# A change to a kernel

A Trainium2 kernel in raw Bass. Each change is traced through the code before it is run; then its result is given, and at the end why.

## The inputs

From the reference program:

~~~python
D_MODEL = 1024
BATCH = 1
SEQ = 512
DEPTH = 1
D_MIX = D_MODEL
D_ATTN = D_MIX // 2
D_LRU = D_MIX - D_ATTN
HEAD_DIM = 64
N_ATTN_HEADS = D_ATTN // HEAD_DIM
N_LRU_BLOCKS = 8
LRU_BLOCK = D_LRU // N_LRU_BLOCKS
CONV_WIDTH = 4
LRU_C = 8.0
Q_BLOCK = 128
N_GROUPS = 4
EXPERTS_PER_GROUP = 4
N_EXPERTS = N_GROUPS * EXPERTS_PER_GROUP
TOP_K_IN_GROUP = 2
D_EXPERT = D_MODEL // 2
LN_EPS = 1e-5
RMS_EPS = 1e-6
NEG_INF = -1e30
DEEPNORM_ALPHA = (2.0 * DEPTH) ** 0.25
DEEPNORM_BETA = (8.0 * DEPTH) ** -0.25
D_IN = 3 * D_ATTN + N_ATTN_HEADS + 2 * D_LRU
_first_inputs = first_inputs
_narrow_inputs = first_inputs
GRID_W = 64
CTX_LEN = 256
NA_HEADS = 8
NA_WIN_R = 8
NA_WIN_C = 16
GQA_HEADS = 8
GQA_KV_HEADS = 2
ROPE_THETA = 10000.0
N_EXPERTS_2 = 32
TOP_K = 4
D_FF = D_MODEL
SWIGLU_LIMIT = 7.0
SWIGLU_ALPHA = 1.702
EXPERT_BLOCK = 128
NORM_EPS = 1e-6
NA_WIDTH = NA_HEADS * HEAD_DIM
GQA_WIDTH = GQA_HEADS * HEAD_DIM
GQA_KV_WIDTH = GQA_KV_HEADS * HEAD_DIM
def setup_inputs(seed=0):
    out = dict(first_inputs(seed))
    for name, value in second_inputs(seed + 1).items():
        if name != "x":
            out[name + "_2"] = value
    return out
def setup_inputs(seed=0):
    import zlib
    import numpy as np
    out = dict(_drawn_inputs(seed))
    spreads = {}
    factors = {'ctx_2': 6.953,
     'c_ctx_2': 2.818,
     'b_mod_2': 8.0,
     'g_pre_mix_2': 8.0,
     'g_post_mix_2': 8.0,
     'g_pre_ffn_2': 8.0,
     'g_post_ffn_2': 28.038,
     'rpb_2': 51.382,
     'g_qnorm_2': 8.0,
     'g_knorm_2': 8.0,
     'b_router_2': 47.466,
     'b_gu_2': 43.319,
     'b_dn_2': 64.0}
    for name, (base, spread) in spreads.items():
        noise = np.random.default_rng([zlib.crc32(name.encode()), seed]).standard_normal(out[name].shape)
        drawn = base * np.exp(spread * noise) if base else spread * noise
        out[name] = __import__('jax').numpy.asarray(drawn.astype(out[name].dtype))
    for name, factor in factors.items():
        out[name] = (out[name] * factor).astype(out[name].dtype)
    return out
~~~

## The kernel

This version passes the check below. Parts that the changes do not touch are left out, as marked.

~~~python
from collections import namedtuple
from contextlib import ExitStack, contextmanager
import concourse.bass as bass
from concourse import mybir
F32 = mybir.dt.float32
F32R = mybir.dt.float32r
I32 = mybir.dt.int32
U32 = mybir.dt.uint32
ALU = mybir.AluOpType
ACT = mybir.ActivationFunctionType
AX = mybir.AxisListType
P = 128
D = 1024
KD = D // P
T = 512
TT = T // P
CTX = 256
TC = CTX // P
HD = 64
NH = 8
DA = 512
ALPHA = 2.0 ** 0.25
# ... lines 23 to 28 stand in the diff
def split3(eng, out, a, b, start, stop):
    eng.matmul(out, a[0], b[0], start=start, stop=False)
    eng.matmul(out, a[0], b[1], start=False, stop=False)
    return eng.matmul(out, a[1], b[0], start=False, stop=stop)
# ... lines 33 to 41 left out
    before = nc.snapshot_sems()
# ... lines 43 to 48 left out
def sems(nc, ctx, prefix, *names):
    return namedtuple("Semaphores", names)(*[nc.alloc_semaphore(name=f"{prefix}_{n}") for n in names])
def stream_sems(nc, ctx, prefix, k, used=None, after=None, offset=0, more_hi=()):
    s = Parts()
# ... lines 53 to 59 stand in the diff
    s.landed = [nc.alloc_semaphore(name=(f"{prefix}_landed{i}")) for i in range(SLOTS)]
    return s
def used_by(s, c, per=0, j=0):
    return s.after[c] if s.after is not None else per * j + (c + 1 + s.offset)
def load_chunk(sp, k, s, src, c, per=0, j=0):
    if per or c >= SLOTS:
        sp.wait_ge(s.chunk_used, used_by(s, c - SLOTS, per, j))
    dst = s.raw[c % SLOTS]
# ... lines 68 to 74 stand in the diff
    if whole:
        act.wait_ge(s.hi_made, per * j + c)
        act.sem_inc(s.hi_made, 1)
        return
    if per or c >= len(s.hi):
        act.wait_ge(s.chunk_used, used_by(s, c - len(s.hi), per, j))
    act.activation(s.hi[c % len(s.hi)], s.raw[c % SLOTS], ACT.Copy).then_inc(s.hi_made, 1)
def make_lo(dve, k, s, c, per=0, j=0, whole=False):
# ... lines 83 to 87 left out
    dve.tensor_tensor(s.lo[c % SLOTS], s.raw[c % SLOTS], s.hi[c % len(s.hi)].bitcast(F32),
                      ALU.subtract).then_inc(s.lo_made, 1)
def chunk_halves(pe, k, s, c, width, per=0, j=0):
    pe.wait_ge(s.lo_made, per * j + c + 1)
    hi = s.hi[c % len(s.hi)].rearrange("p (a b) -> p a b", b=width)
    lo = s.lo[c % SLOTS].rearrange("p (a b) -> p a b", b=width)
    return hi, lo
NBIAS = 6 * KD
COLUMNS = {}
def column_rows(a):
    rows = [("conv_w", a["conv_w"].rearrange("o w (j p) -> (o w j) p", p=P)),
            ("conv_b", a["conv_b"].rearrange("o (j p) -> (o j) p", p=P)),
            ("b_rg", a["b_rg"].rearrange("o (j p) -> (o j) p", p=P)),
            ("b_ig", a["b_ig"].rearrange("o (j p) -> (o j) p", p=P)),
            ("lam", a["lru_lambda"].rearrange("o (j p) -> (o j) p", p=P)),
            ("g_lru", a["g_lru"].rearrange("o (j p) -> (o j) p", p=P)),
# ... lines 104 to 110 left out
    for name, ap in rows:
        COLUMNS[name] = (at, ap.shape[0])
        at += ap.shape[0]
# ... lines 114 to 118 left out
    rows, nrows = column_rows(a)
# ... lines 120 to 124 left out
        block = ctx.enter_context(nc.Block())
        @block.sync
        def _(sp):
            for name, ap in rows:
                at, n = COLUMNS[name]
                sp.dma_start(row_tile[at:at + n, :], ap).then_inc(s.loaded, 16)
            for i, b in enumerate(("b_ada", "b_mod_2")):
                sp.dma_start(bias_tile[i * NBIAS:(i + 1) * NBIAS, :],
                             a[b].rearrange("o (j p) -> (o j) p", p=P)).then_inc(s.loaded, 16)
            sp.dma_start(k.x[:], a["x"].rearrange("o (t p) d -> p (o t) d", p=P)).then_inc(s.x_loaded, 16)
            sp.wait_ge(s.x_loaded, 16)
# ... lines 136 to 159 left out
        def _(pe):
            pe.wait_ge(s.loaded, 16 * (len(rows) + 2))
            pe.wait_ge(s.made, 1)
            pe.transpose(turned, row_tile, k.ident[0:nrows, 0:nrows])
            pe.transpose(bias_turned, bias_tile, k.ident[0:2 * NBIAS, 0:2 * NBIAS]).then_inc(s.turned, 1)
        @block.scalar
        def _(act):
            act.wait_ge(s.copied, 1)
            act.activation(k.silu[:], k.cols[:, COLUMNS["c1"][0]:COLUMNS["c1"][0] + 3 * KD],
                           ACT.Sigmoid).then_inc(s.sig, 1)
        @block.vector
        def _(dve):
            dve.wait_ge(s.turned, 1)
            dve.tensor_copy(k.bias_cols[:], bias_turned)
            dve.tensor_copy(k.cols[:], turned).then_inc(s.copied, 1)
            dve.wait_ge(s.copied, 1)
            dve.wait_ge(s.sig, 1)
            dve.tensor_tensor(k.silu[:], k.silu[:], k.cols[:, COLUMNS["c1"][0]:COLUMNS["c1"][0] + 3 * KD],
                              ALU.mult).then_inc(s.silu, 1)
NQ = 4
NACC = 4
class Modulation:
    def __init__(self, nc, ctx, name, jobs, acc, psum, slots, turns=1):
        self.jobs, self.acc, self.psum, self.slots = jobs, acc, psum, slots
        self.s = sems(nc, ctx, name, "used", "acc", "summed", "put", "stored", "chain")
        self.landed = [nc.alloc_semaphore(name=f"{name}_landed{i}") for i in range(len(slots))]
# ... lines 186 to 193 left out
        self.rows = sum(job[7] is not None for job in jobs)
# ... lines 195 to 197 left out
        for n, ((_, piece), w, _) in enumerate(self.pieces):
# ... lines 199 to 205 left out
    def accumulate(self, k, dve, u):
        for n, q, kk, i in self.steps[u * self.per:(u + 1) * self.per]:
# ... lines 208 to 211 left out
            scale = k.silu[:, KD * cond + 2 * q + kk:KD * cond + 2 * q + kk + 1]
# ... lines 213 to 262 left out
        block = ctx.enter_context(nc.Block())
        @block.sync
        def _(sp):
            m.load(sp)
        @block.vector
        def _(dve):
            m.accumulate(k, dve, 0)
            m.put(k, dve, range(len(jobs)))
        @block.tensor
        def _(pe):
            m.sum(k, pe, range(len(jobs)))
        @block.gpsimd
        def _(pool):
            m.store(pool)
def normalise(nc, k, name, src, ntt, width, dst, centre, eps, gain=None, bias=None, store=None, gate=None):
    halves = width // 512
    with stage(nc) as ctx:
        s = sems(nc, ctx, name, "rows", "chain", "ready", "root", "done", "stored")
# ... lines 281 to 286 left out
        block = ctx.enter_context(nc.Block())
        @block.sync
        def _(sp):
            if gain is not None:
                sp.dma_start(gain_t, gain.partition_broadcast(P)).then_inc(s.rows, 16)
            if bias is not None:
                sp.dma_start(bias_t, bias.partition_broadcast(P)).then_inc(s.rows, 16)
            if gate is not None:
                sp.dma_start(bias_t, gate.partition_broadcast(P)).then_inc(s.rows, 16)
            if store is not None:
                for t in range(ntt):
                    sp.wait_ge(s.done, t + 1)
                    sp.dma_start(store[t], dst[:, t, :]).then_inc(s.stored, 16)
                sp.wait_ge(s.stored, 16 * ntt)
        @block.vector
        def _(dve):
            link = chain(dve, s.chain)
            for t in range(ntt):
# ... lines 305 to 307 left out
            for t in range(ntt):
# ... lines 309 to 317 left out
            if gain is not None:
                dve.wait_ge(s.rows, 16 * (1 + (bias is not None) + (gate is not None)))
            out = src if gate is not None else dst
            if gate is not None:
                link(dve.tensor_tensor(gain_t, gain_t, bias_t, ALU.mult))
            if centre and gain is not None:
                for t in range(ntt):
# ... lines 325 to 328 left out
            for t in range(ntt):
# ... lines 330 to 335 left out
                elif gain is not None:
# ... lines 337 to 341 left out
                    if gate is not None:
# ... lines 343 to 345 left out
                    ins = dve.tensor_scalar(dst[:, t, :], src[:, t, :], rstd[:, t:t + 1], None, ALU.mult)
                ins.then_inc(s.done, 1)
        @block.scalar
# ... lines 349 to 360 stand in the diff
                if i >= 2:
                    pe.wait_ge(s.whole, i - 1)
                for t in range(ntt):
                    ins = pe.transpose(k.psum[:, i % 2, t * P:(t + 1) * P], src[:, t, i * P:(i + 1) * P], k.ident[:])
                ins.then_inc(s.turned, 1)
        @block.scalar
        def _(act):
            for i in range(nk):
                act.wait_ge(s.turned, i + 1)
                if plain is None and i >= 2:
                    act.wait_ge(s.lo, i - 1)
                out = plain[:, i, :] if plain is not None else whole[:, i % 2, :]
                bias = shift[:, i:i + 1] if shift is not None else 0.0
                if shift is not None:
                    ins = act.activation(out, k.psum[:, i % 2, 0:n], ACT.Identity, bias=bias, scale=scale[:, i:i + 1])
                elif scale is not None:
                    ins = act.activation(out, k.psum[:, i % 2, 0:n], ACT.Identity, scale=scale[:, i:i + 1])
                else:
                    ins = act.activation(out, k.psum[:, i % 2, 0:n], ACT.Copy)
                ins.then_inc(s.whole, 1)
                if plain is None:
                    act.wait_ge(s.whole, i + 1)
                    act.activation(hi[:, i, :], whole[:, i % 2, :], ACT.Copy).then_inc(s.hi, 1)
        @block.vector
        def _(dve):
            if plain is None:
                for i in range(nk):
# ... lines 388 to 394 stand in the diff
        for use in ch["uses"]:
            count = use["tokens"] // P if use["kind"] == "T" else ch["width"] // P
            outs += [(n, use, i) for i in range(count)]
    after = [sum(o[0] <= n for o in outs) for n in range(len(chunks))]
    stores = [m for m, (_, use, _) in enumerate(outs) if "store" in use]
    with stage(nc) as ctx:
# ... lines 401 to 406 stand in the diff
            @block.gpsimd
            def _(pool):
                mod.load(pool)
                mod.store(pool)
        @block.sync
        def _(sp):
            for n, ch in enumerate(chunks):
                if n == min(2, len(chunks) - 1):
                    for dst, src in loads:
# ... lines 416 to 422 stand in the diff
                    continue
                eng.wait_ge(s.multiplied, m + 1)
                if m in stores and stores.index(m) >= 4:
# ... lines 426 to 433 left out
        def _(act):
            link = chain(act, s.chain)
            for n in range(min(HI_SLOTS, len(chunks))):
                make_hi(act, k, ss, n)
            for n in range(len(chunks)):
                if not on_dve:
                    empty(act, link, n)
                if n + HI_SLOTS < len(chunks):
                    make_hi(act, k, ss, n + HI_SLOTS)
            for i in range(min(4, len(stores))):
                act.wait_ge(stored[i], 16 * len([x for x in range(len(stores)) if x % 4 == i]))
        @block.vector
        def _(dve):
            link = chain(dve, s.chain)
            for n in range(min(HI_SLOTS, len(chunks))):
                make_lo(dve, k, ss, n)
            if rows is not None or loads:
                dve.wait_ge(s.rows, 16 * (len(loads) + (rows is not None)))
            for n in range(len(chunks)):
                if on_dve:
                    empty(dve, link, n)
                if n + HI_SLOTS < len(chunks):
                    make_lo(dve, k, ss, n + HI_SLOTS)
                if mod is not None:
                    mod.put(k, dve, mod.ready(n - 3))
                    mod.accumulate(k, dve, n)
            if mod is not None:
                for n in range(len(chunks) - 3, len(chunks)):
                    mod.put(k, dve, mod.ready(n))
        @block.tensor
        def _(pe):
            current = None
            for m, (n, use, i) in enumerate(outs):
                ch = chunks[n]
                if n != current:
                    if mod is not None:
                        mod.sum(k, pe, mod.ready(n - 2))
                    w = chunk_halves(pe, k, ss, n, ch["width"])
# ... lines 472 to 474 left out
                nk = ch["src"].shape[1]
# ... lines 476 to 491 left out
def column_chunk(w, first, width=256):
    return w[:, first:first + width].rearrange("(k p) n -> p k n", p=P)
# ... lines 494 to 504 left out
def gates_and_lru(nc, k, a, u, z, cum, t1, t2, t3, t4, xb, gb, xc, r, ig, gl, out):
    NJ = DA // P
    HW = HD
    with stage(nc) as ctx:
# ... lines 509 to 518 left out
        block = ctx.enter_context(nc.Block())
        @block.gpsimd
        def _(pool):
            pool.memset(xb[:, :, 0:3], 0.0)
            pool.memset(w_r, 0.0)
            pool.memset(w_i, 0.0).then_inc(s.zeroed, 1)
        @block.sync
        def _(sp):
            first = 3 * DA
            sp.dma_start(w_f, a["w_in"][0, :, first:first + NH].rearrange("(k p) n -> p k n", p=P),
                         allow_slow_non_contiguous=True).then_inc(s.f_loaded, 16)
            sp.dma_start(b_f, a["b_f"].rearrange("o h -> h o")).then_inc(s.f_loaded, 16)
            sp.wait_ge(s.zeroed, 1)
            for w, t in (("w_rg", w_r), ("w_ig", w_i)):
                for half in range(2):
                    rows = slice(half * HW, (half + 1) * HW)
                    for j in range(NJ):
                        sp.dma_start(t[rows, j, rows], a[w][0, 2 * j + half]).then_inc(s.loaded, 16)
# ... lines 537 to 596 left out
        def _(pe):
            pe.wait_ge(s.split, 2)
            for kk in range(KD):
                ins = split3(pe, k.psum[0:NH, 0, :], (w_hi[:, kk, :], w_lo[:, kk, :]),
                             [x[:, kk, :] for x in u], kk == 0, kk == KD - 1)
            ins.then_inc(s.multiplied, 1)
            pe.wait_ge(s.loaded, 16 * 4 * NJ)
            pe.wait_ge(s.conv, 1)
            pe.wait_ge(s.biased, 1)
            for i, (w, j) in enumerate((w, j) for w in (w_r, w_i) for j in range(NJ)):
                pe.matmul(k.psum[:, i, :], w[:, j, :], xc[:, j, :], start=True, stop=True).then_inc(s.gates, 1)
        @block.scalar
        def _(act):
            act.wait_ge(s.multiplied, 1)
            act.wait_ge(s.f_loaded, 32)
            act.activation(z, k.psum[0:NH, 0, :], ACT.Identity, bias=b_f).then_inc(s.biased, 1)
            act.wait_ge(s.biased, 2)
            act.activation(t1, t1, ACT.Exp, scale=-1.0).then_inc(s.exp, 1)
            act.wait_ge(s.lam, 1)
            act.activation(e, e, ACT.Exp, scale=-1.0).then_inc(s.lam_exp, 1)
# ... lines 617 to 620 left out
            act.activation(flat(gl), flat(gl), ACT.Tanh, scale=0.7978845608028654).then_inc(s.tanh, 1)
# ... lines 622 to 624 left out
            for j in range(NJ):
                act.activation(xc[:, j, :], r[:, j, :], ACT.Tanh, scale=rate[:, j:j + 1]).then_inc(s.tanh_a, 1)
            act.wait_ge(s.tanh_a, NJ)
            for j in range(NJ):
                act.activation(r[:, j, :], r[:, j, :], ACT.Exp, scale=rate[:, j:j + 1]).then_inc(s.tanh_a, 1)
            act.wait_ge(s.variance, 1)
            act.activation(flat(xc), flat(gb), ACT.Sqrt).then_inc(s.root, 1)
def attention(nc, k, name, units, probs, turned, beside=None):
# ... lines 633 to 635 left out
    with stage(nc) as ctx:
# ... lines 637 to 644 left out
        block = ctx.enter_context(nc.Block())
        if m is not None:
            @block.sync
            def _(sp):
                m.load(sp)
            @block.gpsimd
            def _(pool):
                m.store(pool)
# ... lines 653 to 690 left out
        def _(dve):
            link = chain(dve, s.chain)
            def find_max(u):
                dve.wait_ge(s.scored, u + 1)
                if units[u]["bias"] is not None:
                    bias = units[u]["bias"]
                    part = logits[:, u % 2, 0:bias.shape[1]]
# ... lines 698 to 702 left out
            def scale(u):
# ... lines 704 to 711 left out
            for u in range(last + 4):
                if 1 <= u <= last + 1:
                    scale(u - 1)
# ... lines 715 to 723 left out
        def _(act):
# ... lines 725 to 734 left out
            def read_turned(u):
                if u >= 2:
                    act.wait_ge(s.mixed, u - 1)
                for i, (g0, g1) in enumerate(groups[u]):
# ... lines 739 to 741 left out
                                   k.psum[:, 4 + m % 2, 0:(g1 - g0) * P], ACT.Copy).then_inc(s.turned_read, 1)
            for u in range(last + 2):
                if u <= last:
# ... lines 745 to 755 stand in the diff
            flat = lambda t: t.rearrange("p j n -> p (j n)")
            for b, (whole, gain, _, _) in enumerate(branches):
                rstd = k.pair[:, b, :]
                dve.wait_ge(s.summed, b + 1)
                dve.tensor_scalar(rstd, k.psum[:, b, :], 1.0 / DA, 1e-6, ALU.mult, ALU.add).then_inc(s.mean, 1)
            for b, (whole, gain, _, _) in enumerate(branches):
# ... lines 762 to 767 left out
            for b, (whole, _, hi, lo) in enumerate(branches):
                dve.wait_ge(s.hi, b + 1)
                dve.tensor_tensor(flat(lo), flat(whole), flat(hi).bitcast(F32), ALU.subtract)
        @block.tensor
        def _(pe):
            for b in range(len(branches)):
                pe.wait_ge(s.squared, b + 1)
                for j in range(NJ):
                    ins = pe.matmul(k.psum[:, b, :], k.ones[:], squares[b][:, j, :], start=j == 0, stop=j == NJ - 1)
                ins.then_inc(s.summed, 1)
        @block.scalar
        def _(act):
            for b, (whole, _, _, _) in enumerate(branches):
                act.activation(squares[b].rearrange("p j n -> p (j n)"), whole.rearrange("p j n -> p (j n)"),
                               ACT.Square).then_inc(s.squared, 1)
            for b in range(len(branches)):
                act.wait_ge(s.mean, b + 1)
                act.activation(k.pair[:, b, :], k.pair[:, b, :], ACT.Sqrt).then_inc(s.root, 1)
            for b, (whole, _, hi, _) in enumerate(branches):
# ... lines 787 to 797 stand in the diff
                act.activation(flat(hi), flat(whole), ACT.Copy).then_inc(s.hi, 1)
        @block.vector
        def _(dve):
            for i, (whole, hi, lo) in enumerate(tiles):
                dve.wait_ge(s.hi, i + 1)
                dve.tensor_tensor(flat(lo), flat(whole), flat(hi).bitcast(F32), ALU.subtract)
def block_one_mixer(nc, k, a):
    w_1, w_2 = a["w_ada"], a["w_mod_2"]
    g_mix, g_ffn = col(k, "g_mix", 0, KD), col(k, "g_ffn", 0, KD)
    mod, gate = k.mod, k.gate_rows
    modulation(nc, k, "mod1", [(w_1, 0, 0, 0, "plain", mod["sh1"], None, None),
                               (w_1, 0, 1, 0, "plus one", mod["sc1"], None, None)])
    later = [[(w_1, 0, 2, 0, "plus one", mod["gt1"], None, gate[0:1, :]),
             (w_1, 0, 3, 0, "plain", mod["sh2"], None, gate[4:5, :]),
             (w_1, 0, 4, 0, "plus one", mod["sc2"], None, gate[5:6, :]),
             (w_1, 0, 5, 0, "plus one", mod["gt2"], None, gate[1:2, :])],
             [(w_2, 1, 0, 1, "plain", mod["sh1_2"], None, None),
             (w_2, 1, 0, 2, "plain", mod["shc"], None, None),
             (w_2, 1, 1, 1, "gain", mod["sc1_2"], g_mix, None),
             (w_2, 1, 1, 2, "gain", mod["scc"], g_mix, None),
             (w_2, 1, 2, 1, "plain", mod["gt1_2"], None, gate[2:3, :]),
             (w_2, 1, 3, 1, "plain", mod["sh2_2"], None, gate[6:7, :]),
             (w_2, 1, 4, 1, "gain", mod["sc2_2"], g_ffn, gate[7:8, :]),
             (w_2, 1, 5, 1, "plain", mod["gt2_2"], None, gate[3:4, :])]]
    arena = k.arena
    def beside_in(nc, ctx, turns):
        acc = [k.rows[:, 0, :], k.rows[:, 1, :], k.pair[:].rearrange("p a n -> p (a n)"), arena[:, 23060:23060 + D]]
        return Modulation(nc, ctx, "mod1b", later[0], acc, [k.psum[:, b, 0:KD] for b in (4, 5)],
                          [arena[:, CHUNK * i:CHUNK * (i + 1)] for i in range(2)], turns)
    def beside_attention(nc, ctx, turns):
        return Modulation(nc, ctx, "mod2", later[1], [arena[:, 4096 + D * i:4096 + D * (i + 1)] for i in range(NACC)],
                          [k.psum[:, b, 0:KD] for b in (1, 3)], [k.ring[:, i, :] for i in range(SLOTS)], turns)
    def area(first, n, cols, dtype=F32):
        t = (k.arena if dtype is F32 else k.arena_r)[:, first:first + n * cols]
        return t.rearrange("p (a b) -> p a b", a=n)
    xn = area(0, TT, D)
    u = (area(4096, KD, T, F32R), area(8192, KD, T, F32R))
    q, kf, v = area(12288, 4, T), area(14336, 4, T), area(16384, TT, DA)
# ... lines 836 to 842 stand in the diff
        return put
    def put_t(dst, c0):
        def put(act, link, psum, i):
# ... lines 846 to 859 stand in the diff
                  area(6144, 4, T), lru)
    probs, turned, o = area(0, 2, T), area(1024, 2, T), area(2048, 4, T)
    units = []
    for h in range(NH):
        rows, j = slice(HD * (h % 2), HD * (h % 2) + HD), h // 2
        for t in range(TT):
            n = (t + 1) * P
            units.append(dict(
# ... lines 868 to 870 left out
                bias=None, n=n, v=[v[:, g, h * HD:(h + 1) * HD] for g in range(t + 1)],
                out=o[rows, j, t * P:(t + 1) * P]))
    attention(nc, k, "at1", units, probs, turned.rearrange("p b (g n) -> p b g n", n=P), beside_attention)
# ... lines 874 to 880 stand in the diff
    def put(h):
        cols = slice(256 * h, 256 * (h + 1))
        def step(dve, link, psum, i):
            tmp = quarter(k, i)
            link(dve.tensor_tensor(tmp, psum[:, 0:256], gate[:, cols], ALU.mult))
            return dve.scalar_tensor_tensor(out=k.x[:, i, cols], in0=k.x[:, i, cols], scalar=ALPHA,
                                            in1=tmp, op0=ALU.mult, op1=ALU.add)
# ... lines 888 to 894 stand in the diff
    shape[axis] = n
    return ap.broadcast_to(shape)
def route(nc, k, name, u, routers, experts, top, groups):
    E, G = experts, groups
    W = E + G
    R = k.route
    NI = R.max_items + 1
    with stage(nc) as ctx:
# ... lines 903 to 905 left out
        def take(*shape):
            n = 1
            for x in shape:
# ... lines 909 to 911 left out
            if len(shape) == 1:
                return ap
            letters = "abcd"[:len(shape)]
            return ap.rearrange(f"p ({' '.join(letters)}) -> p {' '.join(letters)}",
                                **{x: y for x, y in zip(letters, shape)})
        w, bias, logits = take(KD, W), take(W), take(TT, W)
# ... lines 918 to 928 left out
        block = ctx.enter_context(nc.Block())
        @block.sync
        def _(sp):
            c = 0
            for ws, bs in routers:
                n = ws.shape[1]
                sp.dma_start(w[:, :, c:c + n], ws.rearrange("(k p) n -> p k n", p=P),
                             allow_slow_non_contiguous=True).then_inc(s.loaded, 16)
                sp.dma_start(bias[:, c:c + n], bs.partition_broadcast(P)).then_inc(s.loaded, 16)
                c += n
        @block.tensor
        def _(pe):
            pe.wait_ge(s.loaded, 32 * len(routers))
            for t in range(TT):
                for kk in range(KD):
# ... lines 944 to 960 left out
        def _(act):
            if G:
                act.wait_ge(s.gexp_in, 1)
                act.activation(g_shift, g_shift, ACT.Exp).then_inc(s.gexp, 1)
            act.wait_ge(s.wexp_in, 1)
            act.activation(shifted, shifted, ACT.Exp).then_inc(s.wexp, 1)
# ... lines 967 to 1058 left out
def experts(nc, k, name, m):
    R = k.route
# ... lines 1061 to 1071 left out
    def tiles(n, rounded=False):
# ... lines 1073 to 1077 left out
    gate, sig, prod = (take(512) for _ in range(3))
# ... lines 1079 to 1088 left out
    FIRST = SLOTS
    UP, YB, TB = 0, 4, 6
    with stage(nc) as ctx:
# ... lines 1092 to 1094 left out
        ss = stream_sems(nc, ctx, name, k, offset=FIRST, more_hi=more_hi)
        block = ctx.enter_context(nc.Block())
        PAIRS = (R.max_items - 1) // 2
        def chunks(j, groups, c0):
            return [(c0 + 2 * g + kh, g, kh) for g in range(len(groups)) for kh in range(2)]
        @block.sync
        def _(sp):
            if biased:
                for half in range(2):
                    for b, raw in zip(m.bias, bias_raw):
                        sp.dma_start(raw[32 * half:32 * half + b.shape[0], :], b).then_inc(s.bias, 16)
# ... lines 1106 to 1163 left out
        def _(pe):
# ... lines 1165 to 1181 left out
            def up(p, groups, c0, per, j, before=None):
                for c, g, kh in chunks(j, groups, c0):
# ... lines 1184 to 1198 left out
                    ins.then_inc(ss.chunk_used, 1)
            def down(j, c0, per, jj):
                pe.wait_ge(s.h_lo, jj)
                for q in range(nB):
# ... lines 1203 to 1217 left out
                    ins.then_inc(ss.chunk_used, 1)
# ... lines 1219 to 1247 left out
        def _(act):
# ... lines 1249 to 1260 left out
            def sigmoid(j, half, free=True):
                q = len(A) * j + half
                if m.swiglu:
# ... lines 1264 to 1266 left out
                    act.activation(sig, gate, ACT.Sigmoid, scale=1.702).then_inc(s.sig, 1)
# ... lines 1268 to 1284 left out
            for c in range(nA + nC):
# ... lines 1286 to 1288 left out
                if c == nA + 1 and not m.swiglu:
                    act.wait_ge(ss.chunk_used, FIRST + nA)
# ... lines 1291 to 1293 left out
            with act.Fori(0, PAIRS) as i:
                for p in (1, 2):
                    j = 2 * i + p
                    with act.If(j < n):
                        for l in range(PER):
# ... lines 1299 to 1304 left out
                            if l == nA + 2:
                                if m.swiglu:
                                    sigmoid(j, 0)
                                else:
                                    act.wait_ge(ss.chunk_used, PER * j + (FIRST - nB + nA))
                                    sigmoid(j, 0)
                        act.wait_ge(ss.chunk_used, PER * j + (FIRST + nA))
# ... lines 1312 to 1319 left out
            act.wait_ge(ss.chunk_used, PER * n + FIRST)
            put_y(n - 1)
        @block.vector
        def _(dve):
# ... lines 1324 to 1337 left out
            def clip(j, half, used):
                dve.wait_ge(ss.chunk_used, used + FIRST)
                q = 2 * j + half
                dve.tensor_scalar(gate, k.psum[:, UP + 2 * half, :], 7.0, None, ALU.min).then_inc(s.clipped, 1)
# ... lines 1342 to 1354 left out
            def silu_up(j, used):
                dve.wait_ge(ss.chunk_used, used + FIRST)
# ... lines 1357 to 1360 left out
            dve.sem_inc(ss.chunk_used, FIRST)
# ... lines 1362 to 1425 left out
def combine(nc, k, name, top, y, gate_dram=None):
    R = k.route
# ... lines 1428 to 1430 left out
    gate = k.rows[:, 0, :]
    with stage(nc) as ctx:
        s = sems(nc, ctx, name, "rows", "added", "chain")
        landed_y = [nc.alloc_semaphore(name=(f"{name}_y{i}")) for i in range(NB)]
        block = ctx.enter_context(nc.Block())
        @block.sync
        def _(sp):
            if gate_dram is not None:
                sp.dma_start(gate, gate_dram[0].partition_broadcast(P)).then_inc(s.rows, 16)
            for m in range(TT * top):
                t, r = m // top, m % top
                if m >= NB:
                    sp.wait_ge(s.added, m - NB + 1)
                sp.dma_start(got[:, m % NB, :], y[r * T + t * P:r * T + (t + 1) * P, :]).then_inc(landed_y[m % NB], 16)
# ... lines 1445 to 1465 left out
def moe_inputs(nc, k, name, centre, eps, scale, shift):
    xn = k.arena[:, 0:TT * D].rearrange("p (t d) -> p t d", t=TT)
# ... lines 1468 to 1497 left out
def load_tiles(nc, k, name, loads):
    with stage(nc) as ctx:
        s = sems(nc, ctx, name, "loaded")
        block = ctx.enter_context(nc.Block())
        @block.sync
        def _(sp):
            for dst, src in loads:
                sp.dma_start(dst, src).then_inc(s.loaded, 16)
            sp.wait_ge(s.loaded, 16 * len(loads))
def rotate_heads(nc, k, name, src, heads, ntt, n_rot, gain, scale, outs, scratch, tables):
    n = ntt * heads
    with stage(nc) as ctx:
# ... lines 1510 to 1512 left out
        squares = scratch[:, 64:64 + n * HD].rearrange("p (m d) -> p m d", d=HD)
        cos, sin = tables
        flat = src.rearrange("p t h d -> p (t h) d")
        block = ctx.enter_context(nc.Block())
        @block.sync
        def _(sp):
            sp.dma_start(g, gain.partition_broadcast(P)).then_inc(s.loaded, 16)
        @block.scalar
        def _(act):
            act.wait_ge(s.mean, 1)
            act.activation(rstd, mean, ACT.Sqrt).then_inc(s.root, 1)
# ... lines 1524 to 1554 left out
def neighbour_bias(nc, k, a, table, mask):
    size = NH * RPB_R * RPB_C
    zeros = k.small[0:1, 0:RPB_PAD]
    with stage(nc) as ctx:
        s = sems(nc, ctx, "nb", "zero", "padded", "chain", "masked", "reversed", "read")
        loaded = [nc.alloc_semaphore(name=f"nb_loaded{h}") for h in range(NH)]
        flip = k.pair[:, 0, 0:P]
        span = NDR * GRID_W // 2
        block = ctx.enter_context(nc.Block())
# ... lines 1564 to 1584 left out
        def _(sp):
            sp.wait_ge(s.zero, 1)
            pad = k.rpb_pad.rearrange("(o n) -> o n", o=1)
            sp.dma_start(pad[:, 0:RPB_PAD], zeros).then_inc(s.padded, 16)
            sp.dma_start(pad[:, RPB_PAD + size:], zeros).then_inc(s.padded, 16)
            sp.dma_start(pad[:, RPB_PAD:RPB_PAD + size], a["rpb_2"].rearrange("o h r c -> o (h r c)")).then_inc(s.padded, 16)
            sp.wait_ge(s.padded, 48)
            for h in range(NH):
                for half in range(2):
                    first = RPB_PAD + (h * RPB_R + 1 - half) * RPB_C + WIN_C - 1 - (GRID_W - 1)
                    src = bass.AP(k.rpb_pad.tensor, first, [[1, GRID_W], [RPB_C, NDR], [1, GRID_W]])
                    sp.dma_start(table[64 * (1 - half):64 * (1 - half) + 64, h], src).then_inc(loaded[h], 16)
        @block.tensor
        def _(pe):
            pe.wait_ge(s.masked, 1)
            flat = table.rearrange("p h j c -> p (h j c)")
            for m in range(2 * NH):
                if m % 2 == 0:
                    pe.wait_ge(loaded[m // 2], 32)
                if m >= 4:
                    pe.wait_ge(s.read, m - 3)
                pe.matmul(k.psum[:, m % 4, 0:span], flip, flat[:, m * span:(m + 1) * span],
                          start=True, stop=True).then_inc(s.reversed, 1)
        @block.vector
        def _(dve):
            flat = table.rearrange("p h j c -> p (h j) c")
            rows = NDR // 2
            for m in range(2 * NH):
                dve.wait_ge(s.reversed, m + 1)
                dve.tensor_tensor(flat[:, m * rows:(m + 1) * rows, :],
                                  k.psum[:, m % 4, 0:span].rearrange("p (j c) -> p j c", c=GRID_W),
                                  wide(mask, 1, rows), ALU.add).then_inc(s.read, 1)
def block_two_mixer(nc, k, a):
    def area(first, n, cols, dtype=F32):
        t = (k.arena if dtype is F32 else k.arena_r)[:, first:first + n * cols]
        return t.rearrange("p (a b) -> p a b", a=n)
    xn = area(0, TT, D)
    u = (area(4096, KD, T, F32R), area(8192, KD, T, F32R))
    normalise(nc, k, "n2", k.x, TT, D, xn, False, 1e-6)
    turn(nc, k, "t2", xn, TT, KD, k.mod["sc1_2"], k.mod["sh1_2"], *u)
    ctx_x, ctx_n = area(0, TC, D), area(2048, TC, D)
# ... lines 1626 to 1632 stand in the diff
    def use_f(dst, j0, first, uu, tokens, scale=1.0):
        return dict(kind="F", u=uu, tokens=tokens, put=lambda act, link, psum, i: act.activation(
            dst[:, j0 + i, first:first + tokens], psum[:, 0:tokens], ACT.Copy, scale=scale))
    def use_t(dst, t0, c0, uu, tokens):
        return dict(kind="T", u=uu, tokens=tokens, put=lambda act, link, psum, i: act.activation(
            dst[:, t0 + i, c0:c0 + 256], psum[:, 0:256], ACT.Copy))
    staged = [0]
    def use_gate(branch, c0):
# ... lines 1641 to 1643 left out
        return dict(kind="T", u=u, tokens=T, put=put,
                    store=lambda i: k.branch_gates[branch, i * P:(i + 1) * P, c0:c0 + 256])
    w = a["w_in_2"][0]
    at, chunks = 0, []
    for h in range(2):
        chunks.append((at + 256 * h, [use_f(ka, 2 * h, 0, u, T), use_f(ka, 2 * h, T, uc, CTX)]))
    at += DA
    for h in range(2):
        chunks.append((at + 256 * h, [use_t(va, 0, 256 * h, u, T), use_t(va, TT, 256 * h, uc, CTX)]))
    at += DA
    chunks.append((at, [use_t(kvb, 0, 0, u, T), use_t(kvb, TT, 0, uc, CTX)]))
    at += 2 * KV
    for h in range(2):
        chunks.append((at + 256 * h, [use_f(qa, 2 * h, 0, u, T, HD ** -0.5)]))
    at += DA
    for h in range(2):
        chunks.append((at + 256 * h, [use_t(qb, 0, 256 * h, u, T)]))
    at += DA
# ... lines 1662 to 1668 stand in the diff
    qr, kr = area(4608, TT, DA), area(6656, TT + TC, KV)
    scratch = k.arena[:, 7424:7424 + 4096]
    q_kv = qr.rearrange("p t (m g d) -> p t g m d", m=4, g=2)
    rotate_heads(nc, k, "rq", qb.rearrange("p t (h d) -> p t h d", d=HD), NH, TT, TT, a["g_qnorm_2"][0], HD ** -0.5,
                 [(4 * g, 4, lambda t, g=g: q_kv[:, t, g]) for g in range(2)], scratch, tables)
    kc = area(11520, TT + TC, KV)
    copy_tiles(nc, k, "kc", kc, kvb[:, :, 0:KV])
    rotate_heads(nc, k, "rk", kc.rearrange("p t (h d) -> p t h d", d=HD), 2, TT + TC, TT, a["g_knorm_2"][0], 1.0,
                 [(0, 2, lambda t: kr[:, t, :].rearrange("p (h d) -> p h d", d=HD))], scratch, tables)
    qbt, kbt = area(11520, 4, T), area(13568, 1, KEYS)
    turn(nc, k, "tq", qr, TT, 4, None, None, None, None, plain=qbt)
    turn(nc, k, "tk", kr[:, 0:TT], TT, 1, None, None, None, None, plain=kbt[:, :, 0:T])
    turn(nc, k, "tkc", kr[:, TT:], TC, 1, None, None, None, None, plain=kbt[:, :, T:])
    table = k.arena[:, 4096:4096 + NH * NDR * GRID_W].rearrange("p (h j c) -> p h j c", h=NH, j=NDR)
    neighbour_bias(nc, k, a, table, k.arena[:, 11264:11264 + GRID_W])
    oa, ob = area(14336, 4, T), area(4096, 4, T)
# ... lines 1685 to 1687 left out
    for h in range(NH):
        rows, j = slice(HD * (h % 2), HD * (h % 2) + HD), h // 2
        for t in range(TT):
            q = qa[rows, j, t * P:(t + 1) * P]
            first = NDR - GRID_H - 2 * t
            units.append(dict(
# ... lines 1694 to 1696 left out
                v=[va[:, g, h * HD:(h + 1) * HD] for g in range(TT + TC)], out=oa[rows, j, t * P:(t + 1) * P]))
    attention(nc, k, "na", units, probs, turned)
    units = []
    for h in range(NH):
        kv = h // 4
        rows = slice(HD * kv, HD * kv + HD)
        for t in range(TT):
            q = qbt[rows, h % 4, t * P:(t + 1) * P]
            units.append(dict(
                products=[(slice(0, T), q, kbt[rows, 0, 0:T], True, True),
                          (slice(T, KEYS), q, kbt[rows, 0, T:KEYS], True, True)],
                bias=None, n=KEYS, v=[kvb[:, g, KV + HD * kv:KV + HD * kv + HD] for g in range(TT + TC)],
                out=ob[HD * (h % 2):HD * (h % 2) + HD, h // 2, t * P:(t + 1) * P]))
# ... lines 1710 to 1716 stand in the diff
        def put(dve, link, psum, i):
            out = z[:, i, c0:c0 + 512]
            if branch == 0:
                return dve.tensor_tensor(out, psum, gates[0][:, i, c0:c0 + 512], ALU.mult)
            tmp = k.pair[:, i % 2, :]
            link(dve.tensor_tensor(tmp, psum, gates[1][:, i, c0:c0 + 512], ALU.mult))
            return dve.tensor_tensor(out, out, tmp, ALU.add)
# ... lines 1724 to 1736 stand in the diff
        block = ctx.enter_context(nc.Block())
        @block.vector
        def _(dve):
            dve.tensor_copy(dst, src)
def block_two_moe(nc, k, a, out):
# ... lines 1742 to 1751 left out
    f = k.arena[:, 0:TT * D].rearrange("p (t d) -> p t d", t=TT)
    normalise(nc, k, "n2f", f, TT, D, k.x, False, 1e-6, gain=a["g_post_ffn_2"][0], gate=k.gate_rows[3],
              store=[out[0, t * P:(t + 1) * P, :] for t in range(TT)])
def program(nc, a, out, stop=None, start=None):
    with ExitStack() as ctx:
        def sb(name, shape, dtype=F32):
            return ctx.enter_context(nc.sbuf_tensor("sb_" + name, shape, dtype))
        k = Parts()
        def sb_twice(name, shape):
            at = -(-nc.sbuf_base // 32) * 32
            return sb(name, shape), nc.alloc_sbuf_tensor_at(f"sb_{name}_r", shape, F32R, offset=at)
        k.ring, k.ring_lo = sb_twice("ring", [P, SLOTS, CHUNK])
        k.hi_ring = sb("hi_ring", [P, HI_SLOTS, CHUNK], F32R)
        k.x = sb("x", [P, TT, D])
        k.ident, k.ones, k.before, k.causal = (sb(n, [P, P]) for n in ("ident", "ones", "before", "causal"))
        k.neg_sel = sb("neg_sel", [NH, NH, P])
        k.iota, k.token, k.half_row = sb("iota", [P, P]), sb("token", [P, TT]), sb("half_row", [64, 1])
        k.rows = sb("rows", [P, 2, D])
        k.pair = sb("pair", [P, 2, 512])
        k.small = sb("small", [P, 128])
        k.small_hi, k.small_lo = (sb(n, [P, KD, NH], F32R) for n in ("small_hi", "small_lo"))
        k.cols = sb("cols", [P, column_rows(a)[1]])
        k.bias_cols = sb("bias_cols", [P, 2 * NBIAS])
        k.silu = sb("silu", [P, 3 * KD])
        names = ("sh1", "sc1", "gt1", "sh2", "sc2", "gt2", "shc", "scc", "sh1_2", "sc1_2", "gt1_2", "sh2_2", "sc2_2",
                 "gt2_2")
        mods = sb("mods", [P, len(names), KD])
        k.mod = {n: mods[:, i, :] for i, n in enumerate(names)}
# ... lines 1780 to 1789 left out
        k.gate_rows = nc.dram_tensor("gate_rows", (8, D), F32).ap()
# ... lines 1791 to 1815 left out
~~~

## The check

Each version is built for the chip and then run in the instruction-level simulator with its race detector on. The run must end, and the outputs must be finite and agree with the reference within bounds. A version can fail by a data race, a semaphore race, a deadlock, NaN or inf, wrong values, a read of memory that it has not written, or a refusal by the build. The simulator fills memory that was never written with NaN and refuses most reads of bytes that still belong to an earlier tile.

## Change 1, to the kernel above

~~~diff
--- before.py
+++ after.py
@@ -23,6 +23,7 @@
 NEG = -1e30
 SLOTS = 6
 HI_SLOTS = 3
+AHEAD = 2
 CHUNK = 2048
 ARENA = 24700
 ROUTE_AT = 8192
@@ -53,7 +54,7 @@
     s.hi_made = nc.alloc_semaphore(name=f"{prefix}_hi_made")
     s.lo_made = nc.alloc_semaphore(name=f"{prefix}_lo_made")
     s.chunk_used = used if used is not None else nc.alloc_semaphore(name=(f"{prefix}_chunk_used"))
-    s.after, s.offset = after, offset
+    s.after, s.offset, s.ahead = after, offset, 0
     s.raw = [k.ring[:, i, :] for i in range(SLOTS)]
     s.lo = [k.ring_lo[:, i, :] for i in range(SLOTS)]
     s.hi = [k.hi_ring[:, i, :] for i in range(HI_SLOTS)] + list(more_hi)
@@ -68,7 +69,20 @@
     if len(src.shape) == 3:
         dst = dst.rearrange("p (a b) -> p a b", a=src.shape[1])
     sp.dma_start(dst, src).then_inc(s.landed[c % SLOTS], 16)
+def load_ahead(nc, k, block, name, srcs):
+    if not srcs:
+        return
+    here = nc.alloc_semaphore(name=f"{name}_ahead")
+    @block.sync
+    def _(sp):
+        for i, src in enumerate(srcs):
+            sp.dma_start(k.ring[:, i, :].rearrange("p (a b) -> p a b", a=src.shape[1]), src).then_inc(here, 16)
+        sp.wait_ge(here, 16 * len(srcs))
 def landed(eng, s, c, per=0, j=0):
+    if 0 <= c < s.ahead:
+        return
+    if c % SLOTS < s.ahead:
+        c -= SLOTS
     eng.wait_ge(s.landed[c % SLOTS], (per // SLOTS) * 16 * j + 16 * (c // SLOTS + 1))
 def make_hi(act, k, s, c, per=0, j=0, whole=False):
     landed(act, s, c, per, j)
@@ -349,12 +363,13 @@
         def _(act):
             act.wait_ge(s.ready, 1)
             act.activation(rstd, inv, ACT.Sqrt).then_inc(s.root, 1)
-def turn(nc, k, name, src, ntt, nk, scale, shift, hi, lo, plain=None):
+def turn(nc, k, name, src, ntt, nk, scale, shift, hi, lo, plain=None, ahead=()):
     n = ntt * P
     with stage(nc) as ctx:
         s = sems(nc, ctx, name, "turned", "whole", "hi", "lo")
         whole = k.pair[:, :, 0:n]
         block = ctx.enter_context(nc.Block())
+        load_ahead(nc, k, block, name, ahead)
         @block.tensor
         def _(pe):
             for i in range(nk):
@@ -388,7 +403,7 @@
                     dve.wait_ge(s.hi, i + 1)
                     dve.tensor_tensor(lo[:, i, :], whole[:, i % 2, :], hi[:, i, :].bitcast(F32),
                                       ALU.subtract).then_inc(s.lo, 1)
-def project(nc, k, name, chunks, on_dve=False, rows=None, loads=(), beside=None):
+def project(nc, k, name, chunks, on_dve=False, rows=None, loads=(), beside=None, ahead=0):
     outs = []
     for n, ch in enumerate(chunks):
         ch["width"] = ch["src"].shape[2]
@@ -401,6 +416,7 @@
         s = sems(nc, ctx, name, "multiplied", "emptied", "chain", "rows")
         stored = [nc.alloc_semaphore(name=f"{name}_stored{i}") for i in range(4)] if stores else []
         ss = stream_sems(nc, ctx, name, k, used=s.multiplied, after=after)
+        ss.ahead = ahead
         mod = beside(nc, ctx, len(chunks)) if beside is not None else None
         block = ctx.enter_context(nc.Block())
         if mod is not None:
@@ -416,7 +432,8 @@
                         sp.dma_start(dst, src).then_inc(s.rows, 16)
                     if rows is not None:
                         sp.dma_start(rows[0], rows[1]).then_inc(s.rows, 16)
-                load_chunk(sp, k, ss, ch["src"], n)
+                if n >= ahead:
+                    load_chunk(sp, k, ss, ch["src"], n)
         def empty(eng, link, n):
             for m, (chunk, use, i) in enumerate(outs):
                 if chunk != n:
@@ -745,11 +762,12 @@
                     exp(u)
                 if u >= 1:
                     read_turned(u - 1)
-def norm_branches(nc, k, name, branches, squares):
+def norm_branches(nc, k, name, branches, squares, ahead=()):
     NJ = DA // P
     with stage(nc) as ctx:
         s = sems(nc, ctx, name, "squared", "summed", "chain", "mean", "root", "whole", "hi")
         block = ctx.enter_context(nc.Block())
+        load_ahead(nc, k, block, name, ahead)
         @block.vector
         def _(dve):
             link = chain(dve, s.chain)
@@ -787,11 +805,12 @@
                 act.wait_ge(s.whole, NJ * (b + 1))
                 act.activation(hi.rearrange("p j n -> p (j n)"), whole.rearrange("p j n -> p (j n)"),
                                ACT.Copy).then_inc(s.hi, 1)
-def split_tiles(nc, k, name, tiles):
+def split_tiles(nc, k, name, tiles, ahead=()):
     with stage(nc) as ctx:
         s = sems(nc, ctx, name, "hi")
         flat = lambda t: t.rearrange("p j n -> p (j n)")
         block = ctx.enter_context(nc.Block())
+        load_ahead(nc, k, block, name, ahead)
         @block.scalar
         def _(act):
             for whole, hi, _ in tiles:
@@ -836,7 +855,9 @@
     xb, gb = area(18432, 4, T + 3), area(20492, 4, T)
     cum = k.arena[0:NH, 22540:22540 + T]
     normalise(nc, k, "n1", k.x, TT, D, xn, True, 1e-5)
-    turn(nc, k, "t1", xn, TT, KD, k.mod["sc1"], k.mod["sh1"], *u)
+    gate0 = 3 * DA + NH
+    turn(nc, k, "t1", xn, TT, KD, k.mod["sc1"], k.mod["sh1"], *u,
+         ahead=[column_chunk(a["w_in"][0], gate0 + 256 * h) for h in range(AHEAD)])
     def put_f(dst, j0, offset=0, scale=1.0):
         def put(act, link, psum, i):
             return act.activation(dst[:, j0 + i, offset:offset + T], psum, ACT.Copy, scale=scale)
@@ -846,14 +867,13 @@
             return act.activation(dst[:, i, c0:c0 + 256], psum[:, 0:256], ACT.Copy)
         return put
     w = a["w_in"][0]
-    gate0 = 3 * DA + NH
     chunks = []
     for first, kind, put in ((gate0, "F", lambda h: put_f(xb, 2 * h, 3)), (gate0 + DA, "F", lambda h: put_f(gb, 2 * h)),
                              (0, "F", lambda h: put_f(q, 2 * h, scale=HD ** -0.5)), (DA, "F", lambda h: put_f(kf, 2 * h)),
                              (2 * DA, "T", lambda h: put_t(v, 256 * h))):
         for h in range(2):
             chunks.append(dict(src=column_chunk(w, first + 256 * h), uses=[dict(kind=kind, u=u, tokens=T, put=put(h))]))
-    project(nc, k, "in1", chunks, beside=beside_in)
+    project(nc, k, "in1", chunks, beside=beside_in, ahead=AHEAD)
     t = [k.pair[0:NH, i, :] for i in range(2)] + [k.arena[0:NH, 23060 + 512 * i:23060 + 512 * (i + 1)] for i in range(3)]
     lru = area(8192, 4, T)
     gates_and_lru(nc, k, a, u, t[0], cum, *t[1:], xb, gb, area(0, 4, T), area(2048, 4, T), area(4096, 4, T),
@@ -874,7 +894,8 @@
     mixed = (area(12288, KD, T, F32R), area(16384, KD, T, F32R))
     norm_branches(nc, k, "nb1", [(o, "g_attn", mixed[0][:, 0:4, :], mixed[1][:, 0:4, :]),
                                  (lru, "g_lru", mixed[0][:, 4:8, :], mixed[1][:, 4:8, :])],
-                  [area(4096, 4, T), area(6144, 4, T)])
+                  [area(4096, 4, T), area(6144, 4, T)],
+                  ahead=[column_chunk(a["w_out"][0], 256 * h) for h in range(AHEAD)])
     out_projection(nc, k, "out1", a["w_out"][0], mixed, k.gate_rows[0:1, :], k.arena[:, 0:D])
     normalise(nc, k, "n1b", k.x, TT, D, k.x, True, 1e-5, gain=a["ln1_g"][0], bias=a["ln1_b"][0])
 def out_projection(nc, k, name, w, mixed, gate_dram, gate):
@@ -888,7 +909,8 @@
         return step
     chunks = [dict(src=column_chunk(w, 256 * h), uses=[dict(kind="T", u=mixed, tokens=T, put=put(h))])
               for h in range(D // 256)]
-    project(nc, k, name, chunks, on_dve=True, rows=(gate, gate_dram[0].partition_broadcast(P)))
+    project(nc, k, name, chunks, on_dve=True, rows=(gate, gate_dram[0].partition_broadcast(P)),
+            ahead=AHEAD)
 def wide(ap, axis, n):
     ap = ap.unsqueeze(axis)
     shape = list(ap.shape)
@@ -1626,7 +1648,8 @@
     uc = (area(12288, KD, CTX, F32R), area(14336, KD, CTX, F32R))
     load_tiles(nc, k, "ctx", [(ctx_x, a["ctx_2"].rearrange("o (t p) d -> p (o t) d", p=P))])
     normalise(nc, k, "n2c", ctx_x, TC, D, ctx_n, False, 1e-6)
-    turn(nc, k, "t2c", ctx_n, TC, KD, k.mod["scc"], k.mod["shc"], *uc)
+    turn(nc, k, "t2c", ctx_n, TC, KD, k.mod["scc"], k.mod["shc"], *uc,
+         ahead=[column_chunk(a["w_in_2"][0], 256 * h) for h in range(AHEAD)])
     KEYS = T + CTX
     ka, va, kvb = area(16384, 4, KEYS), area(19456, TT + TC, DA), area(22528, TT + TC, 2 * KV)
     qa, qb = area(0, 4, T), area(2048, TT, DA)
@@ -1662,7 +1685,7 @@
     for branch in range(2):
         for h in range(4):
             chunks.append((at + branch * D + 256 * h, [use_gate(branch, 256 * h)]))
-    project(nc, k, "in2", [dict(src=column_chunk(w, c), uses=uses) for c, uses in chunks])
+    project(nc, k, "in2", [dict(src=column_chunk(w, c), uses=uses) for c, uses in chunks], ahead=AHEAD)
     tables = [k.arena[:, 4096 + 128 * i:4224 + 128 * i].rearrange("p (t a f) -> p t a f", t=TT, a=2) for i in range(2)]
     load_tiles(nc, k, "rot", [(t, a[n].rearrange("(t p) a f -> p t a f", p=P))
                               for t, n in zip(tables, ("cos_table", "sin_table"))])
@@ -1710,7 +1733,8 @@
     attention(nc, k, "gq", units, probs, turned)
     oat = (area(16384, 4, T, F32R), area(18432, 4, T, F32R))
     obt = (area(20480, 4, T, F32R), area(22528, 4, T, F32R))
-    split_tiles(nc, k, "so", [(oa, *oat), (ob, *obt)])
+    split_tiles(nc, k, "so", [(oa, *oat), (ob, *obt)],
+                ahead=[column_chunk(a["w_out_a_2"][0], 512 * h, 512) for h in range(AHEAD)])
     z = area(0, TT, D)
     gates = [area(4096, TT, D), area(8192, TT, D)]
     def put_z(branch, c0):
@@ -1724,13 +1748,14 @@
         return put
     chunks = [dict(src=column_chunk(a[n][0], c0, 512), uses=[dict(kind="T", u=o, tokens=T, put=put_z(b, c0))])
               for b, (n, o) in enumerate((("w_out_a_2", oat), ("w_out_b_2", obt))) for c0 in (0, 512)]
-    project(nc, k, "mg2", chunks, on_dve=True,
+    project(nc, k, "mg2", chunks, on_dve=True, ahead=AHEAD,
             loads=[(gates[b], k.branch_gates[b].rearrange("(t p) d -> p t d", p=P)) for b in range(2)])
     zt = (area(4096, KD, T, F32R), area(8192, KD, T, F32R))
     y = area(12288, TT, D)
-    turn(nc, k, "tz", z, TT, KD, None, None, *zt)
+    turn(nc, k, "tz", z, TT, KD, None, None, *zt,
+         ahead=[column_chunk(a["w_o_2"][0], 256 * h) for h in range(AHEAD)])
     project(nc, k, "out2", [dict(src=column_chunk(a["w_o_2"][0], 256 * h), uses=[use_t(y, 0, 256 * h, zt, T)])
-                            for h in range(D // 256)])
+                            for h in range(D // 256)], ahead=AHEAD)
     normalise(nc, k, "n2y", y, TT, D, k.x, False, 1e-6, gain=a["g_post_mix_2"][0], gate=k.gate_rows[2])
 def copy_tiles(nc, k, name, dst, src):
     with stage(nc) as ctx:
~~~

### Trace

1. The diff, in order.
- Adds `AHEAD = 2`, and `s.ahead` (default 0) in `stream_sems`.
- Adds `load_ahead`: a sync body writing `k.ring[:, i, :]` for i = 0, 1, with semaphore `{name}_ahead`.
- `landed`: returns early for 0 <= c < ahead, and lowers c by SLOTS on slots below `ahead`.
- `turn`, `norm_branches` and `split_tiles` gain `ahead` and call `load_ahead`.
- `project` sets `ss.ahead` and skips `load_chunk` for n < ahead.
- Callers: t1/in1, nb1/out1, t2c/in2, so/mg2, tz/out2. `gate0` moves up.

2. `landed` counts. With ahead = 2 and SLOTS = 6, in1 has 5 × 2 = 10 chunks. Sync skips 0 and 1, then loads 2..9.
- c = 0, 1: return, no wait.
- c = 2: 2 % 6 = 2, not below 2, so the wait is `landed[2]` >= 16, met by chunk 2's load.
- c = 6: slot 0 < 2, c becomes 0, so the wait is `landed[0]` >= 16. The first increment of `landed[0]` in this stage is chunk 6's load.
- c = 7: becomes 1, `landed[1]` >= 16, likewise.
- c = 8: `landed[2]` >= 32, the second load there; c = 9: `landed[3]` >= 32.

in2 starts 2 + 2 + 1 + 2 + 2 and adds 2 × 4, giving 17. c = 12 becomes 6, so the wait is 16 × 2 = 32 on `landed[0]`, whose loads are chunks 6 and 12. c = 16: slot 4, 16 × 3 = 48, from loads 4, 10 and 16. No count is unreachable, and none passes before its own load.

3. Slot reuse. Does chunk 6 overwrite slot 0 while it is in use? `load_chunk` for c = 6 still runs `sp.wait_ge(s.chunk_used, used_by(s, 0))`, with `after[0]` outputs multiplied. Those matmuls wait on `lo_made`, and the lo subtract reads raw and hi, so every reader of slot 0 has finished. Only the loads of n < 2 vanish, and neither had a slot wait (c < SLOTS). The order holds.

4. Which bytes land early? Each pair is compared.
- in1: first entry is `(gate0, ...)`, so chunks 0 and 1 are `column_chunk(w, gate0 + 256 * h)`. `load_ahead` gets the same, and `gate0 = 3 * DA + NH` is set before use.
- out1: `column_chunk(w, 256 * h)` with w = `a["w_out"][0]`; same.
- in2: at = 0, chunks 0 and 1 at 0 and 256 of `a["w_in_2"][0]`; same.
- mg2: first b = 0, `w_out_a_2`, c0 in (0, 512), width 512. The ahead list is `512 * h, 512`; same.
- out2: `a["w_o_2"][0]`, `256 * h`; same.

Shapes: `src.shape[1]` is k. For 1024 rows 8 × 256 = 2048 = CHUNK. For `w_out_a_2`, 512 rows give 4 × 512 = 2048. Both fit the rearranged slot exactly, in the layout `load_chunk` uses.

5. Does the data arrive before the next stage reads it? Two DMAs share `here`, each adding 16, and sync waits for 32. The Trainium skill's DMA page warns that a partial count on a shared semaphore says nothing about one transfer, but the full sum means both have landed. The wait sits last in the sync body, inside the block. ScalarE's first `make_hi` in `project` has no wait of its own, so it depends on the boundary between stages. `load_tiles` hands its tiles on in this same form: sync waits for 16 × len(loads), then a later stage's engines read without a wait. The boundary code itself is partly in the omitted lines of `stage`, but stages exchange k.arena data through it. The ordering chain is DMA, sync wait, block end, ScalarE.

6. Is the ring in use in the carrying stage? `turn` uses k.psum, k.pair, its source, and its destinations in the arena. `norm_branches` prints k.pair, k.psum, k.ones, squares and the branches; its hidden lines 762-767 work on the same branches. `split_tiles` uses only its tiles. None of the printed lines names k.ring or k.ring_lo. `ring_lo` occupies the ring's own bytes (`sb_twice`), so a previous stage's PE reads of lo matter too. Before t1 comes `normalise`; before nb1 comes attention "at1", whose Modulation loads and accumulates through `k.ring`. Its VectorE uses end before that block does. The last sync load there is consumed by `accumulate` in that same stage, so nothing is still in flight when `nb1_ahead` starts.

7. Does anything use the ring between the early load and its project? After t1 only Python closures and lists are built before `project(... "in1")`. After nb1, `out_projection` goes to `project` at once. After t2c, areas and chunk lists only. After "so", closures; after "tz", directly out2. `put_z` uses k.pair. No stage sits between. The in1 companion has its slots at arena 0..4095 and acc in k.rows, k.pair and arena 23060 on; none is a ring slot.

8. Other callers of `landed`. In `experts`, `s.ahead` is 0: `0 <= c < 0` is false and `c % SLOTS < 0` is false, so the wait is unchanged. c is a Python integer there because it indexes the list `s.landed`; the register is j. `Modulation` keeps its own list of len(slots), which is 2 in one case, so this SLOTS-based helper does not suit it; its load lines are omitted.

9. `project` with the skipped loads. The `n == min(2, len - 1)` branch sits outside the new condition, so for out1 (4 chunks) n = 2 still loads the gate rows, and for mg2 the two gates. `s.rows` reaches 16 and 32 as the VectorE waits ask. In out1, mg2 and out2 `landed[0]` and `landed[1]` are neither incremented nor waited on. No deadlock follows.

10. Build items. `turn`, `norm_branches` and `split_tiles` print no other sync body. Calls with the default `ahead=()` return before allocating. One extra semaphore is taken within the stage and no SBUF is added. DMA from sync into SBUF, fp32 to fp32, is the existing kind of load.

11. Weighing. The riskiest new access is ScalarE's unwaited read of ring slots 0 and 1 at the start of each project. It is closed by `sp.wait_ge(here, 16 * len(srcs))` inside the preceding block plus that block's end. The slot arithmetic closes for both 10 and 17 chunks, and the sources match. No fault was found, so a pass is forecast.

Verdict before the run: it passes the check (chance of passing: 93 in 100).

### Result

The version passed the check.

## Why change 1 passed

A near version failed with a data race:

~~~text
RaceCondition: Single-core race (core 0)
READ(sb_ring) without proper synchronization with prior op WRITE(sb_ring) that updates e1_landed4 to 16, but this READ only waited on e1_landed4 >= 0. The prior op is SDMA packets on HWDGE queue of SP (qSPDynamicHW) engines 0,1,2,3,4,5,6,7,8,9,10,11,12,13,14,15 (#96 on engine 0).
[cut]
~~~

From that version to this one:

~~~diff
--- before.py
+++ after.py
@@ -80,5 +80,5 @@
         sp.wait_ge(here, 16 * len(srcs))
 def landed(eng, s, c, per=0, j=0):
-    if c < s.ahead:
+    if 0 <= c < s.ahead:
         return
     if c % SLOTS < s.ahead:
~~~

The change most easily breaks in `landed`, which the expert streams share. They keep `ahead` at 0, and the early return must never fire for them. The `0 <=` in `if 0 <= c < s.ahead:` ensures that: a negative `c` fails the test, `c % SLOTS < 0` is also false, and the wait stays as before.

The near version had `if c < s.ahead:`. With `ahead` 0, any negative `c` returned with no wait. The message shows a read of sb_ring that had waited only on `e1_landed4 >= 0`, while the SP load raised it to 16. The likely caller is `experts`, whose loop carries `per` and `j`. There a negative chunk index (-2 gives slot 4) still means a real load: the wait is `(per // SLOTS) * 16 * j + 16 * (c // SLOTS + 1)`, and for -2 the second term is 0. The call itself is in left-out lines.

The new projects hold by count. Sync waits for 32 on the `_ahead` semaphore before its block ends, and in in1 and in2, the two with more than four chunks, chunk 6 waits on `landed[0]` for 16, its first increment there. The deciding rule comes from the code and the message: each read of a ring slot must be ordered after the load that filled it, by a wait of its own or by a wait that ends before its stage begins.

The trace in hindsight. The forecast was right. Steps 2, 4 and 5 decided it: counts, sources and the full wait for 32. Step 8 reached the right conclusion, an unchanged wait at `ahead` 0, but never asked whether `c` can be negative, the one case that `0 <=` guards. Step 5's stage boundary and step 8's remark on `Modulation` rest on left-out lines. Step 6 looked at what runs before t1 and nb1 only. The pass settles in the simulator that the boundary orders ScalarE's unwaited read of slots 0 and 1; a chip was not run.

To carry over. When a helper that waits for chunks gains an early return, evaluate the new condition for every caller, including those with the default setting and with negative, loop-relative chunk indices.
